# A change to a kernel

A Trainium2 kernel in raw Bass. Each change is traced through the code before it is run; then its result is given, and at the end why.

## The inputs

From the reference program:

~~~python
D_MODEL = 1024
BATCH = 1
SEQ = 1024
DEPTH = 1
RET_HEADS = 4
RET_DK = 128
RET_DV = 128
RET_CHUNK = 128
RET_W = RET_HEADS * RET_DK
RET_VW = RET_HEADS * RET_DV
ATT_Q_HEADS = 8
ATT_KV_HEADS = 2
ATT_HD = 64
ATT_QW = ATT_Q_HEADS * ATT_HD
ATT_KVW = ATT_KV_HEADS * ATT_HD
WINDOW = 128
ATT_BLOCK = 128
ROPE_THETA = 10000.0
D_FF = 2752
EPS = 1e-6
IN_SIZES = (RET_W, RET_W, RET_VW, RET_VW, ATT_QW, ATT_KVW, ATT_KVW, D_MODEL, D_MODEL)
IN_COLS = sum(IN_SIZES)
IN_SPLITS = tuple(int(v) for v in np.cumsum(IN_SIZES)[:-1])
kernel_name = "hybrid_retention_swa_macaron_block"
_drawn_inputs = setup_inputs
def setup_inputs(seed: int = 0) -> dict:
    key = jax.random.key(seed)
    ks = jax.random.split(key, 20)
    def w(k, shape, fan_in):
        return jax.random.normal(k, shape, jnp.float32) * (fan_in ** -0.5)
    def gain(k, n):
        return 1.0 + 0.02 * jax.random.normal(k, (DEPTH, n), jnp.float32)
    base_decay = np.log(-np.log(1.0 - 2.0 ** (-5.0 - np.arange(RET_HEADS)))).astype(np.float32)
    x = jax.random.normal(ks[0], (BATCH, SEQ, D_MODEL), jnp.float32)
    return {
        "x": x,
        "norm_ffn1": gain(ks[1], D_MODEL),
        "ffn1_w_in": w(ks[2], (DEPTH, D_MODEL, 2 * D_FF), D_MODEL),
        "ffn1_w_out": w(ks[3], (DEPTH, D_FF, D_MODEL), D_FF),
        "norm_mix": gain(ks[4], D_MODEL),
        "w_in": w(ks[5], (DEPTH, D_MODEL, IN_COLS), D_MODEL),
        "ret_decay_fwd": jnp.asarray(base_decay)[None] + 0.05 * jax.random.normal(ks[6], (DEPTH, RET_HEADS), jnp.float32),
        "ret_decay_bwd": jnp.asarray(base_decay)[None] + 0.05 * jax.random.normal(ks[7], (DEPTH, RET_HEADS), jnp.float32),
        "ret_gn_gain": gain(ks[8], RET_VW),
        "w_ret_out": w(ks[9], (DEPTH, RET_VW, D_MODEL), RET_VW),
        "att_sink": 0.5 * jax.random.normal(ks[10], (DEPTH, ATT_Q_HEADS), jnp.float32),
        "w_att_out": w(ks[11], (DEPTH, ATT_QW, D_MODEL), ATT_QW),
        "w_out": w(ks[12], (DEPTH, D_MODEL, D_MODEL), D_MODEL),
        "norm_ffn2": gain(ks[13], D_MODEL),
        "ffn2_w_in": w(ks[14], (DEPTH, D_MODEL, 2 * D_FF), D_MODEL),
        "ffn2_w_out": w(ks[15], (DEPTH, D_FF, D_MODEL), D_FF),
        "norm_final": 1.0 + 0.02 * jax.random.normal(ks[16], (D_MODEL,), jnp.float32),
    }
def setup_inputs(seed=0):
    import zlib
    import numpy as np
    out = dict(_drawn_inputs(seed))
    spreads = {}
    factors = {'norm_ffn1': 5.513,
     'norm_mix': 4.344,
     'ret_gn_gain': 24.035,
     'att_sink': 8.0,
     'norm_ffn2': 20.06,
     'norm_final': 8.167}
    for name, (base, spread) in spreads.items():
        noise = np.random.default_rng([zlib.crc32(name.encode()), seed]).standard_normal(out[name].shape)
        drawn = base * np.exp(spread * noise) if base else spread * noise
        out[name] = __import__('jax').numpy.asarray(drawn.astype(out[name].dtype))
    for name, factor in factors.items():
        out[name] = (out[name] * factor).astype(out[name].dtype)
    return out
~~~

## The kernel

This version passes the check below. Parts that the changes do not touch are left out, as marked.

~~~python
from contextlib import ExitStack
import numpy as np
import concourse.bass as bass
from concourse import mybir
F32 = mybir.dt.float32
F32R = mybir.dt.float32r
BF16 = mybir.dt.bfloat16
ALU = mybir.AluOpType
ACT = mybir.ActivationFunctionType
AX = mybir.AxisListType
P = 128
TOK = 1024
HALF = 512
D = 1024
KT = D // P
FF = 2752
FB = FF // P
RH = 4
CH = 8
# ... lines 20 to 33 left out
U_ATT = U_RET + RH * RET_UNITS
# ... lines 35 to 39 left out
KB = 1024
AT_X = 16512
AT_AHI = AT_X + 32 * KB
AT_ALO = AT_AHI + 32 * KB
AT_BHI = AT_ALO + 32 * KB
AT_BLO = AT_BHI + 32 * KB
AT_WHI = AT_BLO + 32 * KB
AT_WLO = AT_WHI + 8 * KB
AT_STAGE = AT_WLO + 8 * KB
AT_GS = AT_STAGE + 8 * KB
AT_SG = AT_GS + 4 * KB
AT_RSTD = AT_SG + 4 * KB
AT_P0 = AT_RSTD + 4 * KB
AT_MATS = AT_P0 + 6 * KB
AT_SMALL = AT_MATS + 3 * 512
AT_GRID = AT_SMALL + 704
def block_program(nc, xT, wstream, mats, grids, cols, params, rope, band, outT, x_spill, gate_spill):
    with ExitStack() as ctx:
        at = nc.alloc_sbuf_tensor_at
        def sem(name):
            return ctx.enter_context(nc.semaphore(name))
        ps = ctx.enter_context(nc.psum_tensor("ps", [P, 8, HALF], F32))
        ctx.enter_context(nc.sbuf_tensor("arena", [P, (AT_GRID + 5 * 512 - AT_X) // 4], F32))
        x = at("x", [P, KT, TOK], F32, offset=AT_X)
        a_hi = at("a_hi", [P, KT, TOK], F32R, offset=AT_AHI)
        a_lo = at("a_lo", [P, KT, TOK], F32R, offset=AT_ALO)
        b_hi = at("b_hi", [P, KT, TOK], F32R, offset=AT_BHI)
        b_lo = at("b_lo", [P, KT, TOK], F32R, offset=AT_BLO)
# ... lines 68 to 70 left out
        gs = at("gs", [P, TOK], F32, offset=AT_GS)
        sg = at("sg", [P, TOK], F32, offset=AT_SG)
        rstd = at("rstd", [P, TOK], F32, offset=AT_RSTD)
        mat = at("mat", [P, 3, P], F32, offset=AT_MATS)
# ... lines 75 to 88 left out
        ident, ones, center = mat[:, 0, :], mat[:, 1, :], mat[:, 2, :]
# ... lines 90 to 93 left out
        grid = at("grid", [P, 4, P], F32, offset=AT_GRID)
        dmat = at("dmat", [P, RH, P], F32, offset=AT_P0)
        rowf = at("rowf", [P, RH, P], F32, offset=AT_P0 + 2 * KB)
        rowb = at("rowb", [P, RH, P], F32, offset=AT_P0 + 4 * KB)
        dtmp = at("dtmp", [P, P], F32, offset=AT_GRID + 2 * KB)
        cosr = at("cosr", [P, TOK], F32, offset=AT_X)
        sinr = at("sinr", [P, TOK], F32, offset=AT_X + 4 * KB)
        q_t = at("q_t", [P, TOK], F32, offset=AT_X + 8 * KB)
        k_t = at("k_t", [P, TOK], F32, offset=AT_X + 12 * KB)
        v_t = at("v_t", [P, TOK], F32, offset=AT_X + 16 * KB)
        k_f = at("k_f", [P, TOK], F32, offset=AT_X + 20 * KB)
        k_b = at("k_b", [P, TOK], F32, offset=AT_X + 24 * KB)
        v_n = at("v_n", [P, TOK], F32, offset=AT_X + 28 * KB)
        y_ret = at("y_ret", [P, RH, TOK], F32, offset=AT_BHI)
        y_att = at("y_att", [P, QA, TOK], F32, offset=AT_BHI + 16 * KB)
        s_f = at("s_f", [P, TOK], F32, offset=AT_BLO)
        s_b = at("s_b", [P, TOK], F32, offset=AT_BLO + 4 * KB)
# ... lines 111 to 116 stand in the diff
        pT0 = at("pT0", [P, 3, HALF], F32, offset=AT_X)
        pT1 = at("pT1", [P, 3, HALF], F32, offset=AT_X + 24 * KB)
        pT = (pT0, pT1)
        km0 = at("km0", [P, (CH + 2) * P], F32, offset=AT_BLO)
        km1 = at("km1", [P, (CH + 2) * P], F32, offset=AT_BLO + 5 * KB)
        km = (km0, km1)
        vpad = at("vpad", [P, CH + 2, P], F32, offset=AT_BLO + 10 * KB)
        bands = at("bands", [P, 2, CH * P], BF16, offset=AT_BLO + 15 * KB)
        qs = at("qs", [P, QA, P], F32, offset=AT_BLO + 19 * KB)
        vs = at("vs", [P, 2, 3, P], F32, offset=AT_BLO + 21 * KB)
        p0 = at("p0", [P, GRP, 3 * P], F32, offset=AT_P0)
        p1 = at("p1", [P, GRP, 3 * P], F32, offset=AT_BLO + 24 * KB)
        pr = (p0, p1)
        gate_in = at("gate_in", [P, 2, 2, TOK], F32, offset=AT_X)
        merged = at("merged", [P, TOK], F32, offset=AT_X + 16 * KB)
        merged2 = at("merged2", [P, TOK], F32, offset=AT_X + 20 * KB)
        w_loaded = [sem("w_loaded0"), sem("w_loaded1")]
        x_loaded = [sem(f"x_loaded{m}") for m in range(KT)]
        const_loaded, grid_loaded = sem("const_loaded"), sem("grid_loaded")
        rope_loaded = sem("rope_loaded")
        x_back = sem("x_back")
        gate_back = [sem("gate_back0"), sem("gate_back1")]
        x_spilled = sem("x_spilled")
        gate_spilled = [sem("gate_spilled0"), sem("gate_spilled1")]
        stored = sem("stored")
        whi_done = sem("whi_done")
        wlo_done = sem("wlo_done")
        unit_done = sem("unit_done")
        evac = sem("evac")
        ahi_done, alo_done = sem("ahi_done"), sem("alo_done")
        bhi_done, blo_done = sem("bhi_done"), sem("blo_done")
        silu_done, sr_done, tail_step = sem("silu_done"), sem("sr_done"), sem("tail_step")
        acc_zero, sq_done, acc_done = sem("acc_zero"), sem("sq_done"), sem("acc_done")
        sums_done, std_done, rinv_done = sem("sums_done"), sem("std_done"), sem("rinv_done")
        spread_done, rstd_done = sem("spread_done"), sem("rstd_done")
        prep_act, prep_dve = sem("prep_act"), sem("prep_dve")
        rope_ready, rot_term, rotated = sem("rope_ready"), sem("rot_term"), sem("rotated")
        k_turned, k_nat, v_turned, v_nat = sem("k_turned"), sem("k_nat"), sem("v_turned"), sem("v_nat")
# ... lines 155 to 160 stand in the diff
        va_turned, va_nat = sem("va_turned"), sem("va_nat")
        qs_done, vs_done = sem("qs_done"), sem("vs_done")
        half_done, half_evac = sem("half_done"), sem("half_evac")
        s_done, banded, max_done = sem("s_done"), sem("banded"), sem("max_done")
        m_done, bias_done = sem("m_done"), sem("bias_done")
        exp_done, den_done, rden_done, p_done = sem("exp_done"), sem("den_done"), sem("rden_done"), sem("p_done")
        p_turned, pT_done, pv_done, yatt_done = sem("p_turned"), sem("pT_done"), sem("pv_done"), sem("yatt_done")
        sig_done, part_done, merged_done = sem("sig_done"), sem("part_done"), sem("merged_done")
        out_done = sem("out_done")
        block = ctx.enter_context(nc.Block())
        def tile(t, m):
            return t[:, bass.ds(m, 1), :].rearrange("p o n -> p (o n)")
        def flat(a):
            return a.rearrange("p a n -> p (a n)")
        def span(t, start, n):
            return t[:, bass.ds(start, n)]
        def slot(bank):
            return flat(ps[:, bank:bank + 2, :])
        def unit_bank(n):
            if U_OUT <= n < U_FFN2:
                return 4 + 2 * (n % 2)
            return 2 * (n % 2)
        def f32(a):
            return a.bitcast(F32)
        @block.sync
        def _(sp):
            def load_w(n, parity, first=False):
                if not first:
                    sp.wait_ge(wlo_done, n - 1)
# ... lines 190 to 197 stand in the diff
            load_w(U_OUT + 1, 0)
            sp.wait_ge(blo_done, FB + 1 + KT)
            sp.wait_ge(x_spilled, 16 * KT)
            with sp.Fori(0, KT // 2) as i:
                for b in range(2):
                    sp.wait_ge(x_back, 32 * i + 16 * (b + SEED))
                    sp.dma_start(tile(x, 2 * i + b), x_spill[bass.ds(2 * i + b, 1), :, :].rearrange("o p n -> (o p) n")
                                 ).then_inc(x_back, 16)
                    load_w(2 * i + (U_OUT + 2 + b), 1 - b)
            load_w(U_OUT + KT + 2, 1)
            with sp.Fori((U_OUT + KT + 3) // 2, UNITS // 2) as i:
                for b in range(2):
                    load_w(2 * i + b, b)
            for m in range(KT):
                sp.wait_ge(out_done, m + 1)
                sp.dma_start(outT[m, :, :], x[:, m, :]).then_inc(stored, 16)
            sp.wait_ge(stored, 16 * KT)
        @block.tensor
        def _(pe):
            def k_step(out_banks, k, parity, mhi, mlo, r, first, final):
                for part, (w, moving) in enumerate(((w_hi, mhi), (w_hi, mlo), (w_lo, mhi))):
                    for half, bank in enumerate(out_banks):
                        if bank is not None:
                            mm = pe.matmul(ps[:, bank, :], w[0:r, parity, k, :],
                                           moving[0:r, k, HALF * half:HALF * half + HALF],
                                           start=first and part == 0, stop=final and part == 2)
                return mm
            def pass3(out_banks, k_range, parity, mhi, mlo, rows=None, ready=None, between=None):
                last = None
                for k in k_range:
# ... lines 228 to 230 left out
                    last = k_step(out_banks, k, parity, mhi, mlo, r, k == k_range[0], k == k_range[-1])
# ... lines 232 to 234 left out
            def unit(n, parity, bank, mhi, mlo, ready=None, k_range=range(KT), rows=None, between=None):
                pe.wait_ge(wlo_done, n + 1)
                pe.wait_ge(evac, n - 1)
                pass3((bank, bank + 1), k_range, parity, mhi, mlo, rows, ready, between).then_inc(unit_done, 1)
            def first_block():
                def part(u, k):
                    if k == 0:
                        pe.wait_ge(wlo_done, u + 1)
                    mm = k_step((2 * u, 2 * u + 1), k, u, a_hi, a_lo, P, k == 0, k == KT - 1)
                    if k == KT - 1:
                        mm.then_inc(unit_done, 1)
                for k in range(KT):
                    pe.wait_ge(alo_done, k + 1)
                    part(0, k)
                    if k >= 2:
                        part(1, k - 2)
                sums(0)
                part(1, KT - 2)
                spread(0)
                part(1, KT - 1)
            def sums(p):
# ... lines 256 to 258 left out
                for t in range(CH):
                    s = slice(P * t, P * t + P)
                    mm = pe.matmul(ps[:, 4, t:t + 1], rstd[:, s], ones[:, 0:1], start=True, stop=p < 3)
                    if p == 3:
                        mm = pe.matmul(ps[:, 4, t:t + 1], sg[:, s], ones[:, 0:1], start=False, stop=True)
                mm.then_inc(sums_done, 1)
            def spread(p):
                pe.wait_ge(rinv_done, p + 1)
                for t in range(CH):
                    mm = pe.matmul(ps[:, 6 + t // 4, P * (t % 4):P * (t % 4) + P], rinv[:, t:t + 1].to_broadcast([P, P]),
                                   ident, start=True, stop=True)
                mm.then_inc(spread_done, 1)
            def ffn(n0, a0, b0, p):
                a_ready = lambda k: pe.wait_ge(alo_done, a0 + k + 1)
                def in_block(n, first=False):
                    for u in range(2):
                        par_n = (n0 + u) % 2
                        unit(n + u, par_n, 2 * par_n, a_hi, a_lo, a_ready if first and u == 0 else None,
                             between=(lambda k: spread(p) if k == 0 else None) if first and u == 1 else None)
                        if first and u == 0:
                            sums(p)
                def out_units(g, tiles):
# ... lines 281 to 283 left out
                    if g == 2:
                        full = GROUPS[g]
                        def part(n, k_range):
                            for k in k_range:
                                b_ready(k)
                                mm = k_step((2 * (n % 2), 2 * (n % 2) + 1), k, n % 2, b_hi, b_lo,
                                            P if k < full else 64, k == 0, k == full)
                            return mm
# ... lines 292 to 294 left out
                        part(n, range(full))
                        pe.wait_ge(wlo_done, n2 + 1)
                        pe.wait_ge(evac, n2 - 1)
                        part(n2, range(2))
                        part(n, (full,)).then_inc(unit_done, 1)
                        part(n2, range(2, full + 1)).then_inc(unit_done, 1)
# ... lines 301 to 307 left out
                else:
                    in_block(n0, first=True)
                with pe.Fori(1, GROUPS[0]) as i:
                    in_block(2 * i + n0)
                out_units(0, KT)
                with pe.Fori(0, GROUPS[1]) as i:
                    in_block(2 * i + (n0 + IN_AT[1]))
                out_units(1, KT)
                with pe.Fori(0, GROUPS[2]) as i:
                    in_block(2 * i + (n0 + IN_AT[2]))
                n = n0 + TAIL_AT
                unit(n, n % 2, 2 * (n % 2), a_hi, a_lo)
                out_units(2, KT)
            def turn(src, bank, done):
                for c in range(CH):
                    mm = pe.transpose(ps[:, bank + c // 4, P * (c % 4):P * (c % 4) + P], src[:, P * c:P * c + P], ident)
                mm.then_inc(done, 1)
            def chunk(bank, c):
# ... lines 326 to 331 stand in the diff
            with pe.Fori(0, RH) as h:
                def ret_unit(j):
                    n = U_RET + j
                    unit(RET_UNITS * h + n, n % 2, 2 * (n % 2), a_hi, a_lo)
                ret_unit(1)
                ret_unit(2)
                pe.wait_ge(rotated, 2 * h + 2)
                turn(k_t, 4, k_turned)
                ret_unit(3)
                pe.wait_ge(evac, RET_UNITS * h + (U_RET + 3))
                turn(v_t, 6, v_turned)
                pe.wait_ge(k_nat, h + 1)
                for c in range(CH):
                    mm = pe.matmul(chunk(4, c), k_t[:, P * c:P * c + P], q_t[:, P * c:P * c + P], start=True, stop=True)
                mm.then_inc(scored, 1)
                pe.wait_ge(v_nat, h + 1)
                for c in range(CH - 1):
                    mm = pe.matmul(chunk(6, c), k_f[:, P * c:P * c + P], v_n[:, P * c:P * c + P], start=True, stop=True)
                mm.then_inc(kvf_done, 1)
                pe.wait_ge(sc_done, h + 1)
                for c in range(1, CH):
                    mm = pe.matmul(chunk(4, c), k_b[:, P * c:P * c + P], v_n[:, P * c:P * c + P], start=True, stop=True)
                mm.then_inc(kvb_done, 1)
                ret_unit(4)
                pe.wait_ge(sf_done, (CH - 1) * (h + 1))
                pe.wait_ge(sb_done, (CH - 1) * (h + 1))
                pe.wait_ge(q_decayed, h + 1)
                for c in range(CH):
                    s = slice(P * c, P * c + P)
                    pe.matmul(chunk(6, c), v_n[:, s], v_t[:, s], start=True, stop=False)
                    if c > 0:
                        mm = pe.matmul(chunk(6, c), s_f[:, s], q_f[:, s], start=False, stop=c == CH - 1)
                    if c < CH - 1:
                        mm = pe.matmul(chunk(6, c), s_b[:, s], q_b[:, s], start=False, stop=True)
# ... lines 366 to 379 stand in the diff
            pe.wait_ge(yret_done, RH)
            def scores(i, kv):
                for a in range(GRP):
                    mm = pe.matmul(ps[:, 2 + a, 0:3 * P], qs[:, a, :], span(km[kv], i * P, 3 * P), start=True, stop=True)
                mm.then_inc(s_done, 1)
            def turn_p(i, kv, j):
                idx = 3 * kv + j
                if j == 0:
                    pe.wait_ge(p_done, 2 * i + (kv + 1 + SEED))
                if idx == 0:
                    pe.wait_ge(yatt_done, i + SEED)
                    pe.wait_ge(pT_done, 6 * i + SEED)
                else:
                    pe.wait_ge(pT_done, 6 * i + (idx - 1 + SEED))
                for a in range(GRP):
                    mm = pe.transpose(ps[:, 6 + idx % 2, P * a:P * a + P], pr[kv][:, a, P * j:P * j + P], ident)
                mm.then_inc(p_turned, 1)
            def values(i):
                pe.wait_ge(vs_done, i + 1)
                pe.wait_ge(pT_done, 6 * i + (6 + SEED))
                for kv in range(2):
                    for j in range(3):
                        mm = pe.matmul(ps[:, 6, :], vs[:, kv, j, :], pT[kv][:, j, :],
                                       start=kv == 0 and j == 0, stop=kv == 1 and j == 2)
                mm.then_inc(pv_done, 1)
# ... lines 405 to 435 left out
            with pe.Fori(0, KT // 2) as i:
                for b in range(2):
                    n = U_MERGE + b
                    bank = 4 * (n % 2)
# ... lines 440 to 442 left out
                    pass3((bank, bank + 1), range(4), n % 2, a_hi, a_lo, ready=ready)
                    pass3((bank + 2, bank + 3), range(4, 8), n % 2, a_hi, a_lo, ready=ready).then_inc(unit_done, 1)
# ... lines 445 to 454 left out
        def _(act):
            def settle():
                act.nop(nofuse=True)
            def split(n, parity, first=False):
                act.wait_ge(w_loaded[parity], 8 * n + (16 if parity == 0 else 8))
                if not first:
                    act.wait_ge(unit_done, n - 1)
                act.activation(w_hi[:, parity, :, :], stage[:, parity, :, :], ACT.Copy).then_inc(whi_done, 1)
            def a_tile(p, m, t, u):
                def high():
                    settle()
                    act.activation(tile(a_hi, m), tile(x, m), ACT.Copy,
# ... lines 467 to 470 left out
                settle()
# ... lines 472 to 474 left out
            def root(p):
                act.wait_ge(sums_done, p + 1)
                act.activation(std[:, :], ps[:, 4, 0:CH], ACT.Sqrt, bias=eps_col, scale=1.0 / D).then_inc(std_done, 1)
            def stats(p):
                root(p)
                act.wait_ge(spread_done, p + 1)
                act.activation(rstd[:, :], slot(6), ACT.Copy).then_inc(rstd_done, 1)
            def decay_tables():
                act.activation(lg[:, :], decay_in, ACT.Exp).then_inc(prep_act, 1)
                act.wait_ge(grid_loaded, 16)
                act.wait_ge(prep_dve, 1)
# ... lines 486 to 488 left out
                for h in range(RH):
                    act.activation(rowf[:, h, :], grid[:, 2, :], ACT.Exp, scale=lg[:, h:h + 1]).then_inc(prep_act, 1)
                    act.activation(rowb[:, h, :], grid[:, 3, :], ACT.Exp, scale=lg[:, 4 + h:5 + h]).then_inc(prep_act, 1)
                act.wait_ge(prep_dve, 1 + 2 * RH)
                act.activation(dmat[:, :, :], dmat[:, :, :], ACT.Exp).then_inc(prep_act, 1)
            def ffn(n0, s0, b0, p, t0, spill):
                def in_block(i, n, blk, first=False):
                    q = n0 % 2
                    early = first and n0 == 0
                    split(n + (2 if early else 1), q if early else 1 - q)
                    if first:
# ... lines 500 to 503 left out
                    if not early:
                        split(n + 2, q)
                    act.wait_ge(evac, n + 2)
                    settle()
                    act.activation(tile(b_hi, i), sg[:, :], ACT.Copy).then_inc(bhi_done, 1)
                def prefetch_pair(n, q):
                    split(n + 1, 1 - q)
                    split(n + 2, q)
                in_block(0, n0, 0, first=True)
# ... lines 513 to 525 left out
                split(n + 1, (n + 1) % 2)
                act.wait_ge(evac, n + 1)
                act.wait_ge(blo_done, b0 + FB)
                act.activation(sg[0:64, :], gs[0:64, :], ACT.Silu).then_inc(silu_done, 1)
                split(n + 2, n % 2)
                act.wait_ge(tail_step, 2 * (p // 2 + 1))
                act.activation(b_hi[0:64, GROUPS[2], :], sg[0:64, :], ACT.Copy).then_inc(bhi_done, 1)
                nb = n0 + OUT_AT[2]
                last_stream = n0 == U_FFN2
                act.wait_ge(blo_done, b0 + FB + 1)
                def last_pair(i, last=False):
                    for u in range(2):
                        if not last:
                            split(2 * i + (nb + 2 + u), (nb + u) % 2)
                        act.wait_ge(evac, 2 * i + (nb + 1 + u))
                        if spill:
                            act.dma_start(x_spill[bass.ds(2 * i + u, 1), :, :].rearrange("o p n -> (o p) n"),
                                          tile(x, 2 * i + u)).then_inc(x_spilled, 16)
                        a_tile(p + 1 if p == 0 else 3, 2 * i + u, 2 * i + (t0 + u), u)
                with act.Fori(0, KT // 2 - 1 if last_stream else KT // 2) as i:
# ... lines 546 to 563 stand in the diff
                act.dma_start(sinr[:, :], rope[2 * k + 1, :, :]).then_inc(rope_loaded, 16)
            act.wait_ge(x_spilled, 16 * KT)
# ... lines 566 to 571 stand in the diff
                    split(RET_UNITS * h + n, n % 2)
                ret_split(2)
                ret_split(3)
                act.wait_ge(k_turned, h + 1)
                settle()
# ... lines 577 to 586 stand in the diff
                              ).then_inc(gate_spilled[0], 16)
                if last:
                    act.wait_ge(rotated, 2 * RH)
# ... lines 590 to 601 stand in the diff
            with act.Fori(0, RH - 1) as h:
                retention_head(h)
            retention_head(RH - 1, last=True)
            for j in range(2, QA + 3):
                split(U_ATT + j, (U_ATT + j) % 2)
                if j == 3:
                    act.wait_ge(yret_done, RH)
                    act.dma_start(bands[:, :, :], band).then_inc(bands_loaded, 16)
            def exps(i, kv):
                act.wait_ge(bias_done, 2 * i + (kv + 1))
                for a in range(GRP):
                    act.activation(pr[kv][:, a, :], ps[:, 2 + a, 0:3 * P], ACT.Exp, bias=negm[:, a:a + 1],
                                   scale=HD_SCALE, accum_out=rsum[:, a:a + 1])
                act.activation(esnk[:, :], snk[:, :], ACT.Exp).then_inc(exp_done, 1)
            def evac_pT(i, kv):
                for j in range(3):
                    act.wait_ge(p_turned, 6 * i + (3 * kv + j + 1 + SEED))
                    act.activation(pT[kv][:, j, :], ps[:, 6 + (3 * kv + j) % 2, :], ACT.Copy).then_inc(pT_done, 1)
# ... lines 620 to 623 left out
            def output(i):
                act.wait_ge(pv_done, i + (1 + SEED))
                settle()
                act.activation(y_att[:, :, bass.ds(i * P, P)], ps[:, 6, :].rearrange("p (a n) -> p a n", a=QA),
                               ACT.Copy).then_inc(yatt_done, 1)
            def attention_block(i, n, b, before):
                split(n + 1, (U_GATE + b + 1) % 2)
                if before is not None:
                    evac_pT(before, 1)
                else:
                    act.wait_ge(va_turned, 1)
                    act.activation(vpad[:, 1:1 + CH, :].rearrange("p a n -> p (a n)"), slot(6), ACT.Copy).then_inc(va_nat, 1)
# ... lines 636 to 649 left out
            for t in range(2 * RH):
                src = y_ret[:, t, :] if t < RH else y_att[:, t - RH, :]
                if t == RH:
                    output(CH - 1)
                    act.wait_ge(yatt_done, CH + SEED)
                act.activation(a_hi[:, t, :], src, ACT.Copy).then_inc(ahi_done, 1)
# ... lines 656 to 659 left out
            def merge_step(i, b):
                split(2 * i + (U_MERGE + b + 1), (U_MERGE + b + 1) % 2)
# ... lines 662 to 664 left out
                settle()
                act.activation(tile(b_hi, 2 * i + b), merged[:, :], ACT.Copy).then_inc(bhi_done, 1)
# ... lines 667 to 676 left out
            with act.Fori(0, KT // 2) as i:
                for b in range(2):
                    split(2 * i + (U_OUT + b + 1), (U_OUT + b + 1) % 2)
# ... lines 680 to 684 left out
        def _(dve):
# ... lines 686 to 692 left out
            def a_low(p, m, t):
                dve.wait_ge(ahi_done, t + 1)
                dve.scalar_tensor_tensor(out=tile(a_lo, m), in0=tile(x, m), scalar=span(par, 8 * p + m, 1),
                                         in1=f32(tile(a_hi, m)), op0=ALU.mult, op1=ALU.subtract).then_inc(alo_done, 1)
            def add_x(n, bank, m, scale):
                dve.wait_ge(unit_done, n + 1)
                dve.scalar_tensor_tensor(out=tile(x, m), in0=slot(bank), scalar=scale, in1=tile(x, m),
                                         op0=ALU.mult, op1=ALU.add).then_inc(evac, 1)
            def decay_tables():
                dve.wait_ge(prep_act, 1)
                dve.tensor_scalar(lg[:, :], lg[:, :], -1.0, None, ALU.mult).then_inc(prep_dve, 1)
                dve.wait_ge(grid_loaded, 16)
                for h in range(RH):
                    dve.wait_ge(prep_dve, 2 * h + 1)
                    dve.tensor_scalar(dtmp[:, :], grid[:, 0, :], lg[:, h:h + 1], None, ALU.mult).then_inc(prep_dve, 1)
                    dve.wait_ge(prep_dve, 2 * h + 2)
                    dve.scalar_tensor_tensor(out=dmat[:, h, :], in0=grid[:, 1, :], scalar=lg[:, 4 + h:5 + h], in1=dtmp[:, :],
                                             op0=ALU.mult, op1=ALU.add).then_inc(prep_dve, 1)
                dve.wait_ge(prep_act, 5 + 2 * RH)
                dve.tensor_scalar(dmat[:, :, :], dmat[:, :, :], DK_SCALE, None, ALU.mult).then_inc(prep_dve, 1)
                dve.tensor_scalar(kdec[:, :], kdec[:, :], DK_SCALE, None, ALU.mult).then_inc(prep_dve, 1)
            def ffn(n0, s0, sr0, b0, p, t0):
                def in_block(i, n, blk, sblk, first=False):
                    q = n0 % 2
                    if first:
# ... lines 718 to 720 left out
                    dve.tensor_tensor(gs[:, :], slot(2 * q), rstd[:, :], ALU.mult).then_inc(evac, 1)
                    dve.wait_ge(unit_done, n + 2)
                    dve.wait_ge(sr_done, sblk + 1)
                    dve.tensor_tensor(sg[:, :], slot(2 * (1 - q)), gs[:, :], ALU.mult).then_inc(evac, 1)
                    dve.wait_ge(bhi_done, blk + 1)
                    dve.tensor_tensor(tile(b_lo, i), sg[:, :], f32(tile(b_hi, i)), ALU.subtract).then_inc(blo_done, 1)
# ... lines 727 to 730 left out
                in_block(0, n0, b0, sr0, first=True)
# ... lines 732 to 748 left out
                dve.tensor_tensor(gs[:, :], slot(2 * (n % 2)), rstd[:, :], ALU.mult).then_inc(evac, 1)
# ... lines 750 to 756 left out
                dve.tensor_tensor(b_lo[0:64, GROUPS[2], :], sg[0:64, :], f32(b_hi[0:64, GROUPS[2], :]),
                                  ALU.subtract).then_inc(blo_done, 1)
# ... lines 759 to 774 left out
            def rotate(n, bank, term, even, count):
                dve.wait_ge(unit_done, n + 1)
                dve.tensor_tensor(term[0:64, :], slot(bank)[64:128, :], sinr[64:128, :], ALU.mult).then_inc(rot_term, 1)
                dve.tensor_tensor(term[64:128, :], slot(bank)[0:64, :], sinr[0:64, :], ALU.mult).then_inc(rot_term, 1)
                dve.tensor_tensor(even, slot(bank), cosr[:, :], ALU.mult).then_inc(evac, 1)
                dve.wait_ge(rot_term, 2 * count + 2)
                dve.wait_ge(evac, n + 1)
            def scaled(n, bank, out):
                dve.wait_ge(unit_done, n + 1)
                dve.tensor_tensor(out, slot(bank), rstd[:, :], ALU.mult).then_inc(evac, 1)
# ... lines 785 to 790 left out
            def retention_head(h, last=False):
                def at_unit(j):
                    return RET_UNITS * h + (U_RET + j), 2 * ((U_RET + j) % 2)
                n, bank = at_unit(1)
                rotate(n, bank, v_t, k_t[:, :], 2 * h + 1)
                dve.tensor_tensor(k_t[:, :], k_t[:, :], v_t[:, :], ALU.add).then_inc(rotated, 1)
                n, bank = at_unit(2)
                dve.wait_ge(rotated, 2 * h + 2)
                scaled(n, bank, v_t[:, :])
                n, bank = at_unit(3)
                scaled(n, bank, g_r[:, :])
                dve.wait_ge(scored, h + 1)
                dve.tensor_tensor(v_t[:, :].rearrange("p (c n) -> p c n", c=CH),
                                  slot(4).rearrange("p (c n) -> p c n", c=CH),
                                  dmat[:, bass.ds(h, 1), :].to_broadcast([P, CH, P]), ALU.mult).then_inc(sc_done, 1)
                dve.wait_ge(kvf_done, h + 1)
                for c in range(CH - 1):
                    add = ps[:, 6 + c // 4, P * (c % 4):P * (c % 4) + P]
                    if c == 0:
                        dve.tensor_copy(s_f[:, P:2 * P], add).then_inc(sf_done, 1)
                    else:
                        dve.wait_ge(sf_done, (CH - 1) * h + c)
                        dve.scalar_tensor_tensor(out=s_f[:, P * (c + 1):P * (c + 2)], in0=s_f[:, P * c:P * (c + 1)],
                                                 scalar=span(gchunk, h, 1), in1=add,
                                                 op0=ALU.mult, op1=ALU.add).then_inc(sf_done, 1)
                dve.wait_ge(kvb_done, h + 1)
                for k, c in enumerate(range(CH - 2, -1, -1)):
                    add = ps[:, 4 + (c + 1) // 4, P * ((c + 1) % 4):P * ((c + 1) % 4) + P]
                    if k == 0:
                        dve.tensor_copy(s_b[:, P * c:P * (c + 1)], add).then_inc(sb_done, 1)
                    else:
                        dve.wait_ge(sb_done, (CH - 1) * h + k)
                        dve.scalar_tensor_tensor(out=s_b[:, P * c:P * (c + 1)], in0=s_b[:, P * (c + 1):P * (c + 2)],
                                                 scalar=span(gchunk, h + 4, 1), in1=add,
                                                 op0=ALU.mult, op1=ALU.add).then_inc(sb_done, 1)
# ... lines 826 to 834 stand in the diff
                    rotate_q(n, q_a[:, 0, :], 2 * h + 2)
                else:
                    rotate_q(n, q_t[:, :], 2 * h + 2)
                dve.wait_ge(ystd_done, h + 1)
                dve.reciprocal(k_f[:, :], k_f[:, :]).then_inc(yinv_done, 1)
                dve.wait_ge(yinv_done, h + 1)
                dve.tensor_tensor(k_b[:, :], slot(4), k_f[:, :], ALU.mult).then_inc(ynorm_done, 1)
                dve.wait_ge(ynorm_done, h + 1)
                dve.wait_ge(g_silu, h + 1)
                dve.scalar_tensor_tensor(out=tile(y_ret, h), in0=k_b[:, :], scalar=span(par, h + 32, 1), in1=g_r[:, :],
                                         op0=ALU.mult, op1=ALU.mult).then_inc(yret_done, 1)
            rotate_q(U_RET, q_t[:, :], 0)
            with dve.Fori(0, RH - 1) as h:
                retention_head(h)
            retention_head(RH - 1, last=True)
            dve.wait_ge(yret_done, RH)
            for j in range(1, QA):
                n = U_ATT + j
                rotate(n, 2 * (n % 2), rot2, q_a[:, j, :], 2 * RH + j)
                dve.tensor_tensor(q_a[:, j, :], q_a[:, j, :], rot2[:, :], ALU.add).then_inc(rotated, 1)
                dve.wait_ge(rotated, 2 * RH + j + 1)
# ... lines 856 to 863 left out
            rotate(n, 2 * (n % 2), rot2, kc2[:, :], 2 * RH + QA)
            dve.wait_ge(pads, 5)
            for r in range(4):
                rows = slice(32 * r, 32 * r + 32)
                dve.tensor_tensor(km[r % 2][rows, P:P + TOK], kc2[rows, :], rot2[rows, :], ALU.add).then_inc(kmask_done, 1)
# ... lines 869 to 871 left out
            def maxima(i, kv):
                c0 = 2 * i + kv
                dve.wait_ge(s_done, c0 + (1 + SEED))
                for side, s in enumerate((ps[:, 2:6, 0:P], ps[:, 2:6, 2 * P:3 * P])):
# ... lines 876 to 878 left out
                dve.tensor_reduce(mx[:, :], ps[:, 2:6, 0:3 * P], AX.X, ALU.max).then_inc(max_done, 1)
# ... lines 880 to 884 left out
                dve.tensor_tensor(snk[:, :], own, m8[:, :], ALU.subtract).then_inc(m_done, 1)
# ... lines 886 to 896 left out
            def attention_block(i, n, b, stored_gates):
# ... lines 898 to 901 left out
                dve.tensor_tensor(raw[:, 0:HALF], ps[:, 0, :], rstd[:, 0:HALF], ALU.mult).then_inc(half_evac, 1)
# ... lines 903 to 906 left out
                dve.tensor_tensor(raw[:, HALF:TOK], ps[:, 1, :], rstd[:, HALF:TOK], ALU.mult).then_inc(evac, 1)
            dve.wait_ge(bands_loaded, 16)
            for b in range(2):
                attention_block(b, U_GATE + b, b, 16 * (RH + SEED))
            with dve.Fori(1, CH // 2) as it:
                for b in range(2):
                    attention_block(2 * it + b, 2 * it + (U_GATE + b), b, 16 * it + 16 * (RH + SEED))
            dve.wait_ge(evac, U_MERGE)
            for t in range(2 * RH):
                src = y_ret[:, t, :] if t < RH else y_att[:, t - RH, :]
                dve.wait_ge(ahi_done, 2 * KT + t + 1)
                dve.tensor_tensor(a_lo[:, t, :], src, f32(a_hi[:, t, :]), ALU.subtract).then_inc(alo_done, 1)
            dve.memset(rstd[:, :], 0.0).then_inc(acc_zero, 1)
            with dve.Fori(0, KT // 2) as i:
                for b in range(2):
                    n = U_MERGE + b
                    bank = 4 * (n % 2)
# ... lines 924 to 927 left out
                    dve.tensor_tensor(merged[:, :], slot(bank), gate_in[:, b, 0, :], ALU.mult).then_inc(part_done, 1)
                    dve.tensor_tensor(merged2[:, :], slot(bank + 2), gate_in[:, b, 1, :], ALU.mult).then_inc(evac, 1)
# ... lines 930 to 933 left out
                    dve.tensor_tensor(tile(b_lo, 2 * i + b), merged[:, :], f32(tile(b_hi, 2 * i + b)),
                                      ALU.subtract).then_inc(blo_done, 1)
# ... lines 936 to 943 left out
            for m in range(KT):
                dve.scalar_tensor_tensor(out=x[:, m, :], in0=x[:, m, :], scalar=gain[3][:, m:m + 1], in1=slot(6),
                                         op0=ALU.mult, op1=ALU.mult).then_inc(out_done, 1)
        @block.gpsimd
        def _(pool):
            def split(n, parity):
                pool.wait_ge(whi_done, n + 1)
                pool.tensor_tensor(w_lo[:, parity, :, :], stage[:, parity, :, :], f32(w_hi[:, parity, :, :]),
                                   ALU.subtract).then_inc(wlo_done, 1)
# ... lines 953 to 956 left out
            def ffn(n0, s0, z, t0):
                q = n0 % 2
                def in_block(n, sblk, first=False):
                    early = first and n0 == 0
                    split(n + (2 if early else 1), q if early else 1 - q)
                    pool.wait_ge(silu_done, sblk + 1)
                    pool.tensor_tensor(gs[:, :], sg[:, :], rstd[:, :], ALU.mult).then_inc(sr_done, 1)
                    if not early:
                        split(n + 2, q)
                def pair(n):
                    split(n + 1, 1 - q)
                    split(n + 2, q)
                in_block(n0, s0, first=True)
# ... lines 970 to 982 left out
                split(n + 1, (n + 1) % 2)
                split(n + 2, n % 2)
# ... lines 985 to 987 left out
                def last_pair(i, last=False):
                    for u in range(2):
                        if not last:
                            split(2 * i + (nb + 2 + u), (nb + u) % 2)
# ... lines 992 to 997 left out
            split(0, 0)
            split(1, 1)
# ... lines 1000 to 1007 left out
            with pool.Fori(0, RH) as h:
                def ret_split(j):
                    n = U_RET + j
                    split(RET_UNITS * h + n, n % 2)
# ... lines 1012 to 1020 left out
            for j in range(2, QA + 3):
                split(U_ATT + j, (U_ATT + j) % 2)
            with pool.Fori(0, CH // 2) as it:
                for b in range(2):
# ... lines 1025 to 1027 left out
                    pool.wait_ge(rotated, 2 * RH + QA)
                    pool.tensor_copy(qs[:, :, :], q_a[:, :, bass.ds(i * P, P)]).then_inc(qs_done, 1)
                    split(n + 1, (U_GATE + b + 1) % 2)
# ... lines 1031 to 1035 left out
            with pool.Fori(0, KT // 2) as i:
                for b in range(2):
                    split(2 * i + (U_MERGE + b + 1), (U_MERGE + b + 1) % 2)
            pool.wait_ge(acc_zero, 3)
            with pool.Fori(0, KT // 2) as i:
                for b in range(2):
                    split(2 * i + (U_OUT + b + 1), (U_OUT + b + 1) % 2)
                    accumulate(2 * i + (2 * KT + b), b)
            ffn(U_FFN2, FB + 1, 4, 3 * KT)
def _tables():
    p, n = np.arange(P), np.arange(P)
    rel = (n[None, :] - p[:, None]).astype(np.float32)
    mats = np.stack([np.eye(P), np.ones((P, P)), np.eye(P) - 1.0 / P], axis=1).astype(np.float32)
    grids = np.stack([np.maximum(rel, 0), np.maximum(-rel, 0), np.broadcast_to(n + 1, (P, P)),
                      np.broadcast_to(P - n, (P, P))], axis=1).astype(np.float32)
    cols = np.stack([p, P - 1 - p, np.full(P, EPS), np.zeros(P)], axis=1).astype(np.float32)
    pos = np.arange(TOK, dtype=np.float32)
    rope = []
    for half in (64, 32):
        inv = (np.float32(10000.0) ** (-np.arange(half, dtype=np.float32) / np.float32(half))).astype(np.float32)
        ang = (pos[None, :] * inv[p % half][:, None]).astype(np.float32)
# ... lines 1057 to 1064 left out
    return mats, grids, cols, rope, band
def _pairs(lead):
    return [64 * h + 32 * part + d for part in range(2) for h in lead for d in range(32)]
def kernel(**inputs):
# ... lines 1069 to 1090 left out
    for h in range(RH):
# ... lines 1092 to 1099 left out
    params = np.concatenate(
        [a(n).reshape(KT, P).T for n in ("norm_ffn1", "norm_mix", "norm_ffn2", "norm_final")]
        + [a("ret_gn_gain").reshape(RH, P).T]
        + [np.broadcast_to(a(n).reshape(1, -1), (P, a(n).size)) for n in ("att_sink", "ret_decay_fwd", "ret_decay_bwd")], axis=1)
    mats, grids, cols, rope, band = _tables()
    xT = a("x")[0].T.reshape(KT, P, TOK)
    arrays = {"xT": xT, "wstream": wstream, "mats": mats, "grids": grids, "cols": cols, "params": params,
# ... lines 1107 to 1110 left out
    out = nc.dram_tensor("outT", (KT, P, TOK), F32, kind="ExternalOutput").ap()
    x_spill = nc.dram_tensor("x_spill", [KT, P, TOK], F32).ap()
    gate_spill = nc.dram_tensor("gate_spill", [2 * KT, P, TOK], F32).ap()
    block_program(nc, *aps, out, x_spill, gate_spill)
    r = run_bass_kernel_spmd(nc, [arrays], core_ids=[0])
    return np.ascontiguousarray(r.results[0]["outT"].reshape(D, TOK).T)[None]
~~~

## The check

Each version is built for the chip and then run in the instruction-level simulator with its race detector on. The run must end, and the outputs must be finite and agree with the reference within bounds. A version can fail by a data race, a semaphore race, a deadlock, NaN or inf, wrong values, a read of memory that it has not written, or a refusal by the build. The simulator fills memory that was never written with NaN and refuses most reads of bytes that still belong to an earlier tile.

## Change 1, to the kernel above

~~~diff
--- before.py
+++ after.py
@@ -111,6 +111,11 @@
         q_f = at("q_f", [P, TOK], F32, offset=AT_BLO + 8 * KB)
         q_b = at("q_b", [P, TOK], F32, offset=AT_BLO + 12 * KB)
         g_r = at("g_r", [P, TOK], F32, offset=AT_BLO + 16 * KB)
+        y_hi = at("y_hi", [P, TOK], F32R, offset=AT_X + 20 * KB)
+        y_lo = at("y_lo", [P, TOK], F32R, offset=AT_BLO + 20 * KB)
+        sq_hi = at("sq_hi", [P, TOK], F32R, offset=AT_BLO + 24 * KB)
+        sq_lo = at("sq_lo", [P, TOK], F32R, offset=AT_BLO + 28 * KB)
+        mat_r = at("mat_r", [P, 2, P], F32R, offset=AT_GRID)
         q_a = at("q_a", [P, QA, TOK], F32, offset=AT_X + 8 * KB)
         rot2 = at("rot2", [P, TOK], F32, offset=AT_X + 24 * KB)
         kc2 = at("kc2", [P, TOK], F32, offset=AT_X + 28 * KB)
@@ -155,6 +160,7 @@
         q_decayed, scored, sc_done = sem("q_decayed"), sem("scored"), sem("sc_done")
         kvf_done, kvb_done, sf_done, sb_done = sem("kvf_done"), sem("kvb_done"), sem("sf_done"), sem("sb_done")
         g_silu, y_done, y_sb, cen_done = sem("g_silu"), sem("y_done"), sem("y_sb"), sem("cen_done")
+        mat_ready, ylo_done, sqhi_done, sqlo_done = sem("mat_ready"), sem("ylo_done"), sem("sqhi_done"), sem("sqlo_done")
         ysq_done, var_done, ystd_done = sem("ysq_done"), sem("var_done"), sem("ystd_done")
         yinv_done, ynorm_done, yret_done = sem("yinv_done"), sem("ynorm_done"), sem("yret_done")
         pads, kmask_done, bands_loaded = sem("pads"), sem("kmask_done"), sem("bands_loaded")
@@ -190,8 +196,13 @@
                 sp.dma_start(stage[:, parity, :, :],
                              wstream[bass.ds(n, 1), :, :].rearrange("o p (k j) -> (o p) k j", k=KT)
                              ).then_inc(w_loaded[parity], 16)
+            def load_x(m):
+                sp.dma_start(x[:, m, :], xT[m, :, :]).then_inc(x_loaded[m], 16)
             load_w(0, 0, first=True)
+            load_x(0)
             load_w(1, 1, first=True)
+            for m in range(1, KT):
+                load_x(m)
             with sp.Fori(1, (U_OUT + 1) // 2) as i:
                 for b in range(2):
                     load_w(2 * i + b, b)
@@ -326,6 +337,13 @@
                 return ps[:, bank + c // 4, P * (c % 4):P * (c % 4) + P]
             pe.wait_ge(const_loaded, 48)
             ffn(0, 0, 0, 0)
+            def two_pass(bank, exact, mhi, mlo):
+                for part, moving in enumerate((mhi, mlo)):
+                    for half in range(2):
+                        mm = pe.matmul(ps[:, bank + half, :], exact, moving[:, HALF * half:HALF * half + HALF],
+                                       start=part == 0, stop=part == 1)
+                return mm
+            pe.wait_ge(mat_ready, 1)
             unit(U_RET, U_RET % 2, 2 * (U_RET % 2), a_hi, a_lo, lambda k: pe.wait_ge(alo_done, KT + k + 1))
             sums(1)
             spread(1)
@@ -366,14 +384,12 @@
                 mm.then_inc(y_done, 1)
                 ret_unit(5)
                 pe.wait_ge(y_sb, h + 1)
-                for half in range(2):
-                    mm = pe.matmul(ps[:, 4 + half, :], center, k_f[:, HALF * half:HALF * half + HALF], start=True, stop=True)
-                mm.then_inc(cen_done, 1)
+                pe.wait_ge(ylo_done, h + 1)
+                two_pass(4, mat_r[:, 1, :], y_hi, y_lo).then_inc(cen_done, 1)
                 ret_unit(6)
-                pe.wait_ge(ysq_done, h + 1)
-                for half in range(2):
-                    mm = pe.matmul(ps[:, 6 + half, :], ones, k_b[:, HALF * half:HALF * half + HALF], start=True, stop=True)
-                mm.then_inc(var_done, 1)
+                pe.wait_ge(sqhi_done, h + 1)
+                pe.wait_ge(sqlo_done, h + 1)
+                two_pass(6, mat_r[:, 0, :], sq_hi, sq_lo).then_inc(var_done, 1)
             for j in range(1, QA + 2):
                 n = U_ATT + j
                 unit(n, n % 2, 2 * (n % 2), a_hi, a_lo)
@@ -546,18 +562,17 @@
                     last_pair(i)
                 if last_stream:
                     last_pair(KT // 2 - 1, last=True)
-            act.dma_start(mat[:, :, :], mats).then_inc(const_loaded, 16)
             act.dma_start(par[:, :], params).then_inc(const_loaded, 16)
             act.dma_start(col[:, :], cols).then_inc(const_loaded, 16)
-            for m in range(KT):
-                act.dma_start(x[:, m, :], xT[m, :, :]).then_inc(x_loaded[m], 16)
-            act.dma_start(grid[:, :, :], grids).then_inc(grid_loaded, 16)
+            act.dma_start(mat[:, :, :], mats).then_inc(const_loaded, 16)
+            split(0, 0, first=True)
             act.wait_ge(const_loaded, 48)
-            for n in range(2):
-                split(n, n, first=True)
             for m in range(KT):
                 act.wait_ge(x_loaded[m], 16)
                 a_tile(0, m, m, m % 2)
+                if m == 0:
+                    split(1, 1, first=True)
+            act.dma_start(grid[:, :, :], grids).then_inc(grid_loaded, 16)
             ffn(0, 0, 0, 0, KT, spill=True)
             def load_rope(k):
                 act.dma_start(cosr[:, :], rope[2 * k, :, :]).then_inc(rope_loaded, 16)
@@ -566,6 +581,8 @@
             act.wait_ge(acc_done, 2 * KT)
             load_rope(0)
             stats(1)
+            act.wait_ge(prep_dve, 3 + 2 * RH)
+            act.activation(mat_r[:, :, :], mat[:, 1:3, :], ACT.Copy).then_inc(mat_ready, 1)
             def retention_head(h, last=False):
                 def ret_split(j):
                     n = U_RET + j
@@ -577,10 +594,10 @@
                 act.activation(k_f[:, :], slot(4), ACT.Copy, scale=span(kdec, h, 1))
                 act.activation(k_b[:, :], slot(4), ACT.Copy, scale=span(kdec, h + 4, 1)).then_inc(k_nat, 1)
                 ret_split(4)
+                act.wait_ge(v_turned, h + 1)
+                act.activation(v_n[:, :], slot(6), ACT.Copy).then_inc(v_nat, 1)
                 act.wait_ge(evac, RET_UNITS * h + (U_RET + 4))
                 act.activation(g_r[:, :], g_r[:, :], ACT.Silu).then_inc(g_silu, 1)
-                act.wait_ge(v_turned, h + 1)
-                act.activation(v_n[:, :], slot(6), ACT.Copy).then_inc(v_nat, 1)
                 ret_split(5)
                 act.wait_ge(evac, RET_UNITS * h + (U_RET + 5))
                 act.dma_start(gate_spill[bass.ds(2 * h, 1), :, :].rearrange("o p n -> (o p) n"), gs[:, :]
@@ -590,12 +607,15 @@
                     load_rope(1)
                 ret_split(6)
                 act.wait_ge(y_done, h + 1)
-                act.activation(k_f[:, :], slot(6), ACT.Copy).then_inc(y_sb, 1)
+                act.activation(y_hi[:, :], slot(6), ACT.Copy).then_inc(y_sb, 1)
                 act.wait_ge(evac, RET_UNITS * h + (U_RET + 6))
                 act.dma_start(gate_spill[bass.ds(2 * h + 1, 1), :, :].rearrange("o p n -> (o p) n"), sg[:, :]
                               ).then_inc(gate_spilled[1], 16)
                 act.wait_ge(cen_done, h + 1)
                 act.activation(k_b[:, :], slot(4), ACT.Square).then_inc(ysq_done, 1)
+                act.wait_ge(ysq_done, h + 1)
+                settle()
+                act.activation(sq_hi[:, :], k_b[:, :], ACT.Copy).then_inc(sqhi_done, 1)
                 ret_split(7)
                 act.wait_ge(var_done, h + 1)
                 act.activation(k_f[:, :], slot(6), ACT.Sqrt, bias=eps_col, scale=1.0 / P).then_inc(ystd_done, 1)
@@ -826,9 +846,13 @@
                 n, bank = at_unit(4)
                 dve.wait_ge(gate_spilled[0], 16 * h + 16 * SEED)
                 scaled(n, bank, gs[:, :])
+                dve.wait_ge(y_sb, h + 1)
+                dve.tensor_tensor(y_lo[:, :], slot(6), f32(y_hi[:, :]), ALU.subtract).then_inc(ylo_done, 1)
                 n, bank = at_unit(5)
                 dve.wait_ge(gate_spilled[1], 16 * h + 16 * SEED)
                 scaled(n, bank, sg[:, :])
+                dve.wait_ge(sqhi_done, h + 1)
+                dve.tensor_tensor(sq_lo[:, :], k_b[:, :], f32(sq_hi[:, :]), ALU.subtract).then_inc(sqlo_done, 1)
                 n, bank = at_unit(6)
                 if last:
                     scale_rope(1)
~~~

### Trace

Step 1. Hunks, in the diff's order.
- Hunk 1: new F32R views `y_hi` (AT_X + 20 KB, the bytes of `k_f`), `y_lo`, `sq_hi`, `sq_lo` (AT_BLO + 20, 24, 28 KB), and `mat_r` (AT_GRID, 1 KB, the bytes of `grid[:, 0:2, :]`).
- Hunk 2: semaphores `mat_ready`, `ylo_done`, `sqhi_done`, `sqlo_done`.
- Hunk 3: the x loads move to the sync queue, around `load_w(1, 1, first=True)`.
- Hunk 4: `two_pass` is defined on PE, and `pe.wait_ge(mat_ready, 1)` stands before `unit(U_RET, ...)`.
- Hunk 5: the center and variance matmuls become two F32R passes, into banks 4-5 and 6-7.
- Hunk 6: ACT startup: mats load last of three, split(0), then the a_tile loop with split(1) after m = 0, then the grid load.
- Hunk 7: ACT writes `mat_r` after `stats(1)`.
- Hunk 8: the `v_n` copy goes ahead of the silu of `g_r`.
- Hunk 9: ACT writes `y_hi` and `sq_hi`.
- Hunk 10: DVE writes `y_lo` and `sq_lo`.

Step 2. Space and overlaps. `sq_lo` ends at AT_BLO + 32 KB, exactly the end of `b_lo`. `g_r` ends at 20 KB, where `y_lo` starts. `qs` (19 KB), `vs` (21 KB) and `p1` (24 KB) share bytes with the new tiles. `qs` is written after `pool.wait_ge(rotated, 2 * RH + QA)`, a count that DVE reaches only after `dve.wait_ge(yret_done, RH)`. The write of `vs` is in left-out lines. `p1` is written by `exps`, which ACT issues after the retention heads.

Step 3. Does writing `mat_r` destroy grid data still needed? The readers of `grid[:, 0, :]` and `grid[:, 1, :]` are DVE's `decay_tables`. Its increments of `prep_dve` are 1, then two per head for 4 heads, then 2, so 11. The new wait is `act.wait_ge(prep_dve, 3 + 2 * RH)`, also 11. The write therefore follows every such read. ACT's own reads are of `grid[:, 2, :]` and `grid[:, 3, :]`, other bytes. `dtmp` starts at AT_GRID + 2 KB, past the 1 KB of `mat_r`. The source `mat[:, 1:3, :]` is ones and center, so indices 0 and 1 match the uses in hunk 5; 1, 127/128 and -1/128 lose nothing to rounding.

Step 4. When does PE get `mat_ready`? The PE stream after the first FFN is, in print:
`pe.wait_ge(mat_ready, 1)`, `unit(U_RET, ...)`, `sums(1)`, `spread(1)`.
The only increment of `mat_ready` is on ACT: `act.activation(mat_r[:, :, :], mat[:, 1:3, :], ACT.Copy).then_inc(mat_ready, 1)`. The lines ahead of it on ACT are `act.wait_ge(acc_done, 2 * KT)`, `load_rope(0)`, `stats(1)`, and the wait on `prep_dve`.

Question: can `stats(1)` finish while PE stands at the wait? `stats(1)` calls `root(1)`, whose first line is `act.wait_ge(sums_done, p + 1)`, so `sums_done` must reach 2. Increments of `sums_done` come from `sums(p)`, one per call, on its last matmul. Before the wait PE has run `ffn(0, 0, 0, 0)`, in which `first_block` calls `sums(0)` once: the value is 1. The call that brings it to 2 is `sums(1)`, which follows the `mat_ready` wait in PE's own stream.

Step 5. Could another call bring `sums_done` to 2 earlier? `ffn` also calls `sums(p)` in `in_block(..., first=True)`, but that is the `else:` branch, the alternative to the first block; lines 301 to 307 that choose the branch are left out. Even a hidden extra `sums` would not suffice, because `stats(1)` next does `act.wait_ge(spread_done, p + 1)`, so `spread_done` must be 2. `spread(0)` gives 1, and `spread(1)` is after the same wait. The numbering `p + 1` in `sums_done`, `rinv_done` and `spread_done` only makes sense with one call per p, and p = 1 is the printed pair.

Each engine runs its own instruction stream, and the Trainium skill's architecture overview says engines meet only through semaphores; a wait on PE holds the instructions behind it. So PE waits for ACT's `mat_ready`, and ACT waits for PE's `sums(1)`. The cycle holds on every schedule, with no timing in it.

Step 6. Startup, met earlier than the cycle. ACT does `split(0, 0, first=True)` needing `w_loaded[0]`, which sync raises with its first DMA. It then waits `const_loaded` 48, with three loads of 16. `a_tile(0, 0, 0, 0)` waits `x_loaded[0]`; sync issues `load_x(0)` second, with no wait. `split(1, 1, first=True)` waits `w_loaded[1]`, issued third. PE's `first_block` starts `part(1, k - 2)` at k = 2, needing `wlo_done` 2, which Pool's `split(1, 1)` provides after `whi_done` 2. ACT reaches that after m = 0, so nothing stalls. The grid load precedes ACT's `ffn`, and both visible readers wait `grid_loaded`.

Step 7. The head body, had it been reached, head 0. ACT writes `y_hi` after `y_done` 1; the earlier PE reads of `k_f` precede that matmul in PE order. DVE's `y_lo` takes one PSUM input, `slot(6)`, and one SBUF input, after `y_sb`, so ACT's read of those banks has ended. PE waits `ylo_done` before banks 4-5 are written. DVE's `scaled` of unit 5 comes after `y_lo` and needs only `ret_unit(5)`, issued before PE's waits. `sq_hi` reads `k_b` after `ysq_done`; `sq_lo` follows `sqhi_done`; PE waits both. The Sqrt into `k_f`, the bytes of `y_hi`, follows `var_done`, hence both readers of `y_hi`. At head 1 `y_lo` is rewritten after `y_sb` 2, which follows `y_done` 2 on PE, past the head 0 reads. These orders hold.

Step 8. The moved `v_n` copy. It waits `v_turned`, which needs PE's `evac` wait of `U_RET + 3` and not the silu; `g_r` waits `evac` `U_RET + 4` as before. The banks 6-7 read by the copy are rewritten only after `v_nat`. It settles sooner than before and adds no cycle.

Step 9. Forecast. Startup and the first FFN should run through. Then PE is expected to stop at `pe.wait_ge(mat_ready, 1)` while ACT stops in `stats(1)` at `sums_done` 2, which only the PE code behind that wait supplies. No data race or illegal operand was found ahead of it, and the stall does not depend on order among ready instructions. The run should end in a deadlock.

Verdict before the run: it deadlocks (chance of passing: 3 in 100).

### Result

The version deadlocked.

~~~text
DeadlockException: Deadlock detected!
simulate(): machine quiescent with 10 timeline(s) still parked — deadlock:
  Core 0: PE waits for ACT, ACT waits for PE.
  The program has branches, so an instruction said to be still to come may never run.
  Core 0: PE is stuck at I-1226 (EventSemaphore, just before kernel.py:232): mat_ready (Sem159) is 0 and must be >= 1. ACT I-4092 (Activation, kernel.py:585) would add 1, but comes 2 instructions after I-4088, where ACT is stuck.
  Core 0: ACT is stuck at I-4088 (Activation, kernel.py:493): sums_done (Sem134) is 1 and must be >= 2. PE I-1291 (Matmult, kernel.py:272) would add 1, but comes 57 instructions after I-1226, where PE is stuck; 2 more instructions would add to it.
  Core 0: DVE is stuck at I-5238 (Reciprocal, kernel.py:708): std_done (Sem135) is 1 and must be >= 2. ACT I-4088 (Activation, kernel.py:493) would add 1, but ACT is stuck at it; 2 more instructions would add to it.
  Core 0: PL is stuck at I-6323 (TensorTensor, kernel.py:975): whi_done (Sem120) is 69 and must be >= 70. ACT I-4110 (Activation, kernel.py:478) would add 1, but comes 7 instructions after I-4088, where ACT is stuck; 42 more 
~~~

## Trying a fix

Step 4 found this cycle: the message's PE wait for `mat_ready` (0, needs 1) and ACT's wait for `sums_done` (1, needs 2) are its two edges. The repair can put `sums(1)` and `spread(1)` ahead of PE's wait, yet keep it ahead of the first `mat_r` matmul.

~~~diff
--- before.py
+++ after.py
@@ -344,8 +344,8 @@
                                        start=part == 0, stop=part == 1)
                 return mm
-            pe.wait_ge(mat_ready, 1)
             unit(U_RET, U_RET % 2, 2 * (U_RET % 2), a_hi, a_lo, lambda k: pe.wait_ge(alo_done, KT + k + 1))
             sums(1)
             spread(1)
+            pe.wait_ge(mat_ready, 1)
             with pe.Fori(0, RH) as h:
                 def ret_unit(j):
~~~

PE now supplies `sums_done` 2 and `spread_done` 2 before it waits, so `stats(1)` can end and ACT can write `mat_r`. Both `two_pass` calls still follow the wait. The remaining wait is `prep_dve` 11, whose calling place on DVE is left out but likely needs no later PE work. The retention heads run for the first time, so an overlap or operand rule hidden by the deadlock could still show; the printed orders in them hold. Chance of passing: 83 in 100.

The patched version passed the check.

The pass confirms that the cycle was the fault and that the retention heads run with the new tiles in this check; the patched version was not run on a chip. The patch cures the fault and keeps the whole change. The wait still holds `ret_unit(1)` of head 0, which does not read `mat_r`; by the printed counts, just ahead of the first `two_pass` would also do (not run). The try's wait on `prep_dve` rested on left-out DVE lines; the run met no stall there.

## Why change 1 failed

The rule that decides is that an engine may not wait for a value whose producer needs a later increment from that same engine. It follows from the code's semaphore counts, with the Trainium skill's architecture overview on separate instruction streams. Before the change PE had no such wait here, and its matmuls read `center` and `ones` directly. A chip would hang too: the skill's page on hangs lists unsatisfiable semaphore waits as a cause (not run).

The trace in hindsight. Step 4 decided it. Step 5 leaned on left-out lines 301 to 307 for the branch and partly on the numbering of p; the count in the message settles that no extra `sums` had run. Its second argument, on `spread_done`, was not needed. Step 2 left the write of `vs` to left-out lines. Step 7's "needs only `ret_unit(5)`" passes over DVE's printed wait on `gate_spilled[1]`, at head 0 for `16 * SEED`, where the value of `SEED` is not printed. The stall confirms that startup and the first FFN ran, as step 6 held. Steps 7 and 8, on the head body, were not reached in the failing run; the patched version's pass supports them in the simulator only. No second fault showed.

To carry over. When a wait is added to one engine for a value another engine produces, list every wait ahead of the producing instruction and check that none needs, directly or through another engine, an increment issued behind the new wait.
